# A change to a kernel

A Trainium2 kernel in raw Bass. Each change is traced through the code before it is run; then its result is given, and at the end why.

## The inputs

From the reference program:

~~~python
D_MODEL = 1024
BATCH = 1
SEQ = 512
DEPTH = 1
DEC_BATCH = 1
DEC_SEQ = 1024
PAST_LEN = 128
H_RET = 8
DK_RET = 64
DV_RET = 64
RET_CHUNK = 128
H_MLA = 4
MLA_Q_RANK = 256
MLA_KV_RANK = 128
MLA_NOPE = 128
MLA_ROPE = 64
MLA_V = 128
Q_BLOCK = 128
ROPE_BASE = 10000.0
D_MIX = H_RET * DV_RET + H_MLA * MLA_V
D_IN = 2 * H_RET * DK_RET + 2 * H_RET * DV_RET + MLA_Q_RANK + MLA_KV_RANK + MLA_ROPE
N_GROUPS = 4
EXPERTS_PER_GROUP = 8
N_EXPERTS = N_GROUPS * EXPERTS_PER_GROUP
TOP_K = 2
D_EXPERT = 512
MOE_BLOCK = 128
EPS = 1e-6
kernel_name = 'hymba_retnet_mla_hmoe_encoder'
_drawn_inputs = setup_inputs
def setup_inputs(seed: int = 0) -> dict:
    key = jax.random.key(seed)
    ks = jax.random.split(key, 20)
    f32 = jnp.float32
    nrm = lambda k, shape, scale: jax.random.normal(k, shape, f32) * scale
    base_decay = -(5.0 + jnp.arange(H_RET, dtype=f32)) * math.log(2.0)
    return {
        'x_prompt': nrm(ks[0], (BATCH, SEQ, D_MODEL), 1.0),
        'x_sample': nrm(ks[1], (DEC_BATCH, DEC_SEQ, D_MODEL), 1.0),
        'g_mix': 1.0 + nrm(ks[2], (DEPTH, D_MODEL), 0.01),
        'w_in': nrm(ks[3], (DEPTH, D_MODEL, D_IN), D_MODEL ** -0.5),
        'ret_log_decay': base_decay[None, None, :] + nrm(ks[4], (DEPTH, 2, H_RET), 0.1),
        'ret_gn_g': 1.0 + nrm(ks[5], (DEPTH, H_RET * DV_RET), 0.01),
        'mla_q_norm_g': 1.0 + nrm(ks[6], (DEPTH, MLA_Q_RANK), 0.01),
        'w_q_up': nrm(ks[7], (DEPTH, MLA_Q_RANK, H_MLA * (MLA_NOPE + MLA_ROPE)), MLA_Q_RANK ** -0.5),
        'mla_kv_norm_g': 1.0 + nrm(ks[8], (DEPTH, MLA_KV_RANK), 0.01),
        'w_kv_up': nrm(ks[9], (DEPTH, MLA_KV_RANK, H_MLA * (MLA_NOPE + MLA_V)), MLA_KV_RANK ** -0.5),
        'w_out': nrm(ks[10], (DEPTH, D_MIX, D_MODEL), D_MIX ** -0.5),
        'g_ffn': 1.0 + nrm(ks[11], (DEPTH, D_MODEL), 0.01),
        'w_router_group': nrm(ks[12], (DEPTH, D_MODEL, N_GROUPS), D_MODEL ** -0.5),
        'w_router_expert': nrm(ks[13], (DEPTH, D_MODEL, N_EXPERTS), D_MODEL ** -0.5),
        'w_exp_gate': nrm(ks[14], (DEPTH, N_EXPERTS, D_MODEL, D_EXPERT), D_MODEL ** -0.5),
        'w_exp_up': nrm(ks[15], (DEPTH, N_EXPERTS, D_MODEL, D_EXPERT), D_MODEL ** -0.5),
        'w_exp_down': nrm(ks[16], (DEPTH, N_EXPERTS, D_EXPERT, D_MODEL), D_EXPERT ** -0.5),
        'g_final': 1.0 + nrm(ks[17], (D_MODEL,), 0.01),
    }
def setup_inputs(seed=0):
    import zlib
    import numpy as np
    out = dict(_drawn_inputs(seed))
    spreads = {}
    factors = {'g_mix': 3.03,
     'ret_gn_g': 5.763,
     'mla_q_norm_g': 8.0,
     'mla_kv_norm_g': 7.256,
     'g_ffn': 3.097,
     'g_final': 5.744}
    for name, (base, spread) in spreads.items():
        noise = np.random.default_rng([zlib.crc32(name.encode()), seed]).standard_normal(out[name].shape)
        drawn = base * np.exp(spread * noise) if base else spread * noise
        out[name] = __import__('jax').numpy.asarray(drawn.astype(out[name].dtype))
    for name, factor in factors.items():
        out[name] = (out[name] * factor).astype(out[name].dtype)
    return out
~~~

## The kernel

This version passes the check below. Parts that the changes do not touch are left out, as marked.

~~~python
from contextlib import ExitStack
import numpy as np
import concourse.bass as bass
from concourse import mybir
F32 = mybir.dt.float32
F32R = mybir.dt.float32r
BF16 = mybir.dt.bfloat16
I32 = mybir.dt.int32
U32 = mybir.dt.uint32
ALU = mybir.AluOpType
ACT = mybir.ActivationFunctionType
AX = mybir.AxisListType
P = 128
D = 1024
KD = D // P
SEQS = ((0, 4), (4, 8))
TILES = 12
TOK = TILES * P
HR, DR = 8, 64
# ... lines 20 to 27 left out
class Steps:
    def __init__(self, eng, sem, per):
        self.eng, self.sem, self.per, self.base, self.n = eng, sem, per, 0, 0
    def begin(self, i):
        self.base, self.n = i * self.per, 0
    def end(self):
        assert self.n == self.per, (self.n, self.per)
    def done(self, ins):
# ... lines 36 to 43 left out
    for half in (0, 1):
        body(0, half, False)
    with eng.Fori(1, tiles // 2 - 1) as r:
        for half in (0, 1):
            body(r, half, False)
    for half in (0, 1):
        body(tiles // 2 - 1, half, half == 1)
def settle_waits(eng, tick):
    eng.sem_inc(tick, 1)
def three_passes(pe, out, st_hi, st_lo, mv_hi, mv_lo, first, last):
    pe.matmul(out, st_hi, mv_hi, start=first, stop=False)
    pe.matmul(out, st_hi, mv_lo, start=False, stop=False)
    return pe.matmul(out, st_lo, mv_hi, start=False, stop=last)
def phase_sems(nc, ctx):
    sems = []
    def clear():
# ... lines 60 to 66 left out
def phase_project(nc, x_all, w_in, g_mix, g_q, g_kv, rope, ident_d, log_decay, gn_g, dist_d, index_d, span_d, mid, mixT):
    with ExitStack() as ctx:
        def sb(name, shape, dt=F32):
            return ctx.enter_context(nc.sbuf_tensor("a_" + name, shape, dt))
        sems = phase_sems(nc, ctx)
        def sem(name):
            return phase_sem(nc, sems, "a_" + name)
        N = TILES
        NST = 6
        HW = DR // 2
        w_hi, w_lo = sb("w_hi", [P, 3, KD, 512], F32R), sb("w_lo", [P, 3, KD, 512], F32R)
        x_sb = sb("x_sb", [P, 2, D])
        xT_hi, xT_lo = sb("xT_hi", [P, 2, D], F32R), sb("xT_lo", [P, 2, D], F32R)
        late = sb("late", [P, NST, 512])
# ... lines 81 to 90 left out
        ident = sb("ident", [P, P])
# ... lines 92 to 101 left out
        gate = [late[:, i] for i in range(2)]
# ... lines 103 to 122 left out
        s_whi, s_wlo = sem("whi"), sem("wlo")
        s_x = [sem("x0"), sem("x1")]
        s_xt, s_hi, s_lo = sem("xt"), sem("hi"), sem("lo")
# ... lines 126 to 138 left out
        s_pg, s_gate, s_gate2 = sem("pg"), sem("gate"), sem("gate2")
# ... lines 140 to 144 left out
        for first, tiles in SEQS:
# ... lines 146 to 156 left out
        def _(sp):
# ... lines 158 to 163 left out
            def load_w(m):
                k, cols, _, _, raw = piece(m)
# ... lines 166 to 219 left out
        def _(pool):
            nc.gpsimd.memset(eps[:], EPS).then_inc(s_eps, 1)
            w_v = w_in.rearrange("(p k) n -> p k n", k=KD)
            for m in range(2 * KD, 5 * KD):
                k, cols, _, _, raw = piece(m)
# ... lines 225 to 248 left out
        def _(pe):
# ... lines 250 to 258 left out
            def project(g, n, out, ks):
                w = COLS[g][1]
                for k in ks:
                    if n == (0 if g in (V, K) else N):
                        pe.wait_ge(s_wlo, g * KD + k + 1)
                    rows = slice(k * P, (k + 1) * P)
# ... lines 265 to 282 left out
            def scores(t, odd):
# ... lines 284 to 292 left out
                rows = slice(odd * DR, (odd + 1) * DR)
                for pair in range(HR // 2):
                    cols = slice(pair * P, (pair + 1) * P)
# ... lines 296 to 563 left out
        def _(dve):
            def lo_of_x(n):
                for b in range(2):
                    cols = slice(b * 512, (b + 1) * 512)
# ... lines 568 to 623 left out
            def scan(t, part):
# ... lines 625 to 627 left out
                for i in due:
                    _, rows, a, b = scan_steps[i]
# ... lines 630 to 784 left out
W_QN, W_KT, W_VT, W_QR, W_CAT = 0, 1024, 1536, 2048, 2560
def phase_latent(nc, mid, w_cat, w_out, rope, ident_d, mixT, w_fold):
    SCALE = float(NOPE + ROPE) ** -0.5
    BLK = TILES // 4
    with ExitStack() as ctx:
        def sb(name, shape, dt=F32):
            return ctx.enter_context(nc.sbuf_tensor("c_" + name, shape, dt))
        sems = phase_sems(nc, ctx)
        def sem(name):
            return phase_sem(nc, sems, "c_" + name)
        ident = sb("ident", [P, P])
        angles = sb("angles", [P, TILES, 2, DR])
        work = sb("work", [P, 4096])
        w_hi, w_lo = sb("w_hi", [P, W_CAT], F32R), sb("w_lo", [P, W_CAT], F32R)
# ... lines 799 to 806 left out
        nmax, total, share = (sb(n, [P, 2]) for n in ("nmax", "total", "share"))
# ... lines 808 to 822 left out
        s_whi, s_wlo, s_ohi, s_olo = sem("whi"), sem("wlo"), sem("ohi"), sem("olo")
# ... lines 824 to 830 left out
        s_s, s_peak, s_exp, s_share, s_pn = sem("s"), sem("peak"), sem("exp"), sem("share"), sem("pn")
# ... lines 832 to 836 left out
        NU = len(units)
        halves = [SEQS[s][1] // 4 for s, _, _, _ in units]
        done = [sum(halves[:u]) for u in range(NU + 1)]
# ... lines 840 to 873 left out
        def _(pe):
# ... lines 875 to 892 left out
            def queries(b):
                pe.wait_ge(s_mlo, 2)
                cols = slice(b * 512, (b + 1) * 512)
# ... lines 896 to 904 left out
            def rotary(n):
                pe.wait_ge(s_wlo, 2)
                pe.wait_ge(s_vhi if n % 2 == 0 else s_vlo, n // 2 + 1)
                for j in range(2):
                    for k in range(2):
                        cols = slice((2 * n + j) * P, (2 * n + j + 1) * P)
# ... lines 911 to 928 left out
            def fold(h):
# ... lines 930 to 933 left out
                rows = slice(W_VT + h * P, W_VT + (h + 1) * P)
                for c in range(2):
                    cols = slice(c * 512, (c + 1) * 512)
# ... lines 937 to 961 left out
            def scores(u):
                s, h, b, j = units[u]
                first, tiles = SEQS[s]
# ... lines 965 to 988 left out
            def weigh(g):
                s, h, b = groups[g]
                first, tiles = SEQS[s]
# ... lines 992 to 1010 left out
        def _(act):
            act.wait_ge(s_w, 16)
            nc.scalar.copy(w_hi[:, 0:W_VT], w_raw[:, 0:W_VT]).then_inc(s_whi, 1)
            def split_tile(t):
                act.wait_ge(s_ct[t % 3], 16 * (t // 3 + 1))
                cols = slice(t * P, (t + 1) * P)
                x3 = stage[t % 3].rearrange("p (k i) -> p k i", k=4)
                nc.scalar.copy(cq_hi[:, :, cols], x3[:, 0:2, :])
                nc.scalar.copy(key_hi[:, :, cols], x3[:, 2:4, :]).then_inc(s_chi, 1)
# ... lines 1020 to 1023 left out
            def take_values(b):
                act.wait_ge(s_v, 2 * b + 1)
                nc.scalar.copy(v_hi[:, 4 * b:4 * b + 4, :].rearrange("p t d -> p (t d)"), po[:]).then_inc(s_vhi, 1)
# ... lines 1027 to 1042 left out
            def split_out(h):
# ... lines 1044 to 1048 left out
                nc.scalar.copy(w_hi[:, 0:1024], o_raw[h % 2]).then_inc(s_ohi, 1)
# ... lines 1050 to 1059 left out
            nc.scalar.activation(w_hi[:, W_QR:W_CAT], w_raw[:, W_QR:W_CAT], ACT.Copy, scale=SCALE).then_inc(s_whi, 1)
# ... lines 1061 to 1107 left out
            def take_hi(u):
                g, j = u // 4, u % 4
                for i, c in enumerate(banks(u)):
                    act.wait_ge(s_pt, done[u] + i + 1)
# ... lines 1112 to 1116 left out
            def take_out(g):
# ... lines 1118 to 1122 left out
                nc.scalar.copy(oT[:, g % 2, :], po[:]).then_inc(s_oev, 1)
# ... lines 1124 to 1132 left out
        def _(dve):
            nc.vector.memset(key_lo[DR:P, 1, :].bitcast(F32), 0.0).then_inc(s_zero, 1)
            dve.wait_ge(s_whi, 1)
            nc.vector.tensor_tensor(w_lo[:, 0:W_VT], w_raw[:, 0:W_VT], w_hi[:, 0:W_VT].bitcast(F32),
                                    ALU.subtract).then_inc(s_wlo, 1)
            def split_tile(t):
                dve.wait_ge(s_chi, t + 1)
                cols = slice(t * P, (t + 1) * P)
# ... lines 1141 to 1145 left out
                nc.vector.tensor_tensor(key_lo[0:DR, 1, cols], x3[0:DR, 3, :], key_hi[0:DR, 1, cols].bitcast(F32),
                                        ALU.subtract).then_inc(s_clo, 1)
            def take_m(c):
                cols = slice(c * 512, (c + 1) * 512)
                dve.wait_ge(s_mhi, c + 1)
                nc.vector.scalar_tensor_tensor(out=m_lo[:, cols], in0=pt[:, cols], scalar=SCALE,
                                               in1=m_hi[:, cols].bitcast(F32), op0=ALU.mult,
                                               op1=ALU.subtract).then_inc(s_mlo, 1)
# ... lines 1154 to 1157 left out
            def take_queries(b):
                for h in range(HM):
                    cols = slice(b * 512, (b + 1) * 512)
                    dve.wait_ge(s_qhi, HM * b + h + 1)
                    nc.vector.tensor_tensor(q_lo[:, h, cols], ps[h // 2][:, (h % 2) * 512:(h % 2 + 1) * 512],
                                            q_hi[:, h, cols].bitcast(F32), ALU.subtract).then_inc(s_qlo, 1)
# ... lines 1164 to 1180 left out
            def rot_lo(n):
                dve.wait_ge(s_rhi, n + 1)
                hi, lo = (rot[:, n % 2, :, :, a * DR:(a + 1) * DR] for a in range(2))
                nc.vector.tensor_tensor(lo, lo, hi, ALU.subtract).then_inc(s_rlo, 1)
            def split_out(h):
                dve.wait_ge(s_ohi, h + 1)
                nc.vector.tensor_tensor(w_lo[:, 0:1024], o_raw[h % 2], w_hi[:, 0:1024].bitcast(F32),
                                        ALU.subtract).then_inc(s_olo, 1)
# ... lines 1189 to 1194 left out
            nc.vector.scalar_tensor_tensor(out=w_lo[:, W_QR:W_CAT], in0=w_raw[:, W_QR:W_CAT], scalar=SCALE,
                                           in1=w_hi[:, W_QR:W_CAT].bitcast(F32), op0=ALU.mult,
                                           op1=ALU.subtract).then_inc(s_wlo, 1)
# ... lines 1198 to 1234 left out
            def normalize(u):
# ... lines 1236 to 1238 left out
                nc.vector.reciprocal(share[:, one], total[:, one]).then_inc(s_share, 1)
                dve.wait_ge(s_share, u + 1)
                if u >= 2:
                    dve.wait_ge(s_pt, done[u - 1])
                nc.vector.tensor_scalar(pn_sb[u % 2][:, 0:S], p_sb[u % 2][:, 0:S], share[:, one], None,
                                        ALU.mult).then_inc(s_pn, 1)
            def take_lo(u):
                j = u % 4
                for i, c in enumerate(banks(u)):
                    dve.wait_ge(s_phi, done[u] + i + 1)
                    nc.vector.tensor_tensor(pT3_lo[:, 4 * i:4 * i + 4, j * P:(j + 1) * P],
                                            pt[:, c * 512:(c + 1) * 512].rearrange("p (k i) -> p k i", k=4),
                                            pT3_hi[:, 4 * i:4 * i + 4, j * P:(j + 1) * P].bitcast(F32),
                                            ALU.subtract).then_inc(s_plo, 1)
# ... lines 1253 to 1261 left out
NE, NG, EPG = 32, 4, 8
FE = 512
ROWS = TILES * P
MORE = 2 * ROWS // (P + 1)
AHEAD = 5
NBLK = NE + MORE + AHEAD
NEVER = 1.0e30
NOWHERE = 1 << 20
def phase_mix(nc, mixT, x_all, w_out, w_fold, g_ffn, w_rg, w_re, ident_d, route_d, blocks_d, x_mid, h_rows, table,
              gates, blocks, n_pairs, s_tick, s_tock, raw, s_raw0, w_exp, shares):
    with ExitStack() as ctx:
        def sb(name, shape, dt=F32):
            return ctx.enter_context(nc.sbuf_tensor("d_" + name, shape, dt))
        sems = phase_sems(nc, ctx)
        def sem(name):
            return phase_sem(nc, sems, "d_" + name)
        ident = sb("ident", [P, P])
        route = sb("route", [P, 2 * NE + 2 * P])
        e_id, e_grp = route[:, 0:NE], route[:, NE:2 * NE]
        before, ones = route[:, 2 * NE:2 * NE + P], route[:, 2 * NE + P:]
        stage = sb("stage", [P, 3, D])
        w_hi, w_lo = sb("w_hi", [P, KD, D], F32R), sb("w_lo", [P, KD, D], F32R)
# ... lines 1284 to 1288 left out
        x2, h_sb, hT = sb("x2", [P, 2, D]), sb("h_sb", [P, 2, D]), sb("hT", [P, D])
# ... lines 1290 to 1308 left out
        who, gone, base = (sb(n, [P, MORE + AHEAD]) for n in ("who", "gone", "base"))
# ... lines 1310 to 1312 left out
        pp = ctx.enter_context(nc.psum_tensor("d_pp", [P, 512], F32))
        s_const, s_init, s_zero = sem("const"), sem("init"), sem("zero")
        s_raw = [sem(f"raw{i}") for i in range(3)]
        s_whi, s_wlo = sem("whi"), sem("wlo")
        s_in, s_xr = ([sem(f"{n}{i}") for i in range(2)] for n in ("in", "xr"))
        s_mhi, s_mlo, s_po, s_x2, s_sq, s_root, s_rstd, s_h = (
            sem(n) for n in ("mhi", "mlo", "po", "x2", "sq", "root", "rstd", "h"))
        s_ht, s_htev, s_r, s_rev, s_hot, s_pp, s_spot = (sem(n) for n in ("ht", "htev", "r", "rev", "hot", "pp", "spot"))
# ... lines 1321 to 1326 left out
        def _(sp):
            sp.dma_start(ident[:], ident_d).then_inc(s_const, 16)
# ... lines 1329 to 1332 left out
            sp.dma_start(blocks[:].rearrange("p a n -> p (a n)"), blocks_d).then_inc(s_const, 16)
# ... lines 1334 to 1336 left out
            for k in range(KD):
                if k >= 3:
                    sp.wait_ge(s_wlo, k - 2)
# ... lines 1340 to 1357 left out
        def _(pool):
# ... lines 1359 to 1370 left out
            pool.dma_start(table.rearrange("(p n) a -> p (n a)", p=P), empty[:]).then_inc(s_tab[1], 16)
            pool.dma_start(x_mid[TILES], x_all[0]).then_inc(s_spare, 16)
            pool.wait_ge(s_tab[1], 16)
            def tile(r, half, last):
                t = 2 * r + half
                pool.wait_ge(s_x2, t + 1)
                settle_waits(pool, s_tick)
                pool.dma_start(x_mid[t], x2[:, half, :]).then_inc(s_keep[half], 16)
                pool.wait_ge(s_h, t + 1)
                settle_waits(pool, s_tick)
                pool.dma_start(h_rows[t], h_sb[:, half, :]).then_inc(s_keep[half], 16)
                if not (isinstance(t, int) and t == 0):
                    enter(t - 1, 1 - half)
            def enter(t, half):
                pool.wait_ge(s_spot, t + 1)
                settle_waits(pool, s_tick)
                for c in range(2):
                    pool.indirect_dma_start(out=table, out_offset=bass.IndirectOffsetOnAxis(
                        ap=spot_i[:, half, c:c + 1], axis=0), in_=entry[:, half, c, :],
                        in_offset=None).then_inc(s_tab[half], 16)
# ... lines 1391 to 1393 left out
            settle_waits(pool, s_tick)
# ... lines 1395 to 1401 left out
        def _(pe):
            pe.wait_ge(s_const, 96)
            def project(t, half):
                pe.wait_ge(s_mlo, t + 1)
                pe.wait_ge(s_x2, t - 1 if not isinstance(t, int) else max(0, t - 1))
                for b in range(2):
                    for k in range(KD):
                        if isinstance(t, int) and t == 0 and b == 0:
                            pe.wait_ge(s_wlo, k + 1)
                        rows = slice(k * P, (k + 1) * P)
# ... lines 1412 to 1416 left out
            def place_in_queue(t):
                pe.wait_ge(s_hot, t + 1)
                pe.matmul(pp[:, 0:NE], before, hot[:, 2, :], start=True, stop=False)
                pe.matmul(pp[:, 0:NE], ones, seen[:], start=False, stop=True).then_inc(s_pp, 1)
            def tile(r, half, last):
# ... lines 1422 to 1424 left out
                pe.wait_ge(s_h, t + 1)
                pe.wait_ge(s_htev, 2 * t)
                for b in range(2):
# ... lines 1428 to 1430 left out
                    ins.then_inc(s_ht, 1)
# ... lines 1432 to 1442 left out
            pe.matmul(pp[:, 0:NE], ones, seen[:], start=True, stop=True).then_inc(s_count, 1)
        @block.scalar
        def _(act):
            def split(t, r, half):
                act.wait_ge(s_in[half], 16 * (r + 1))
                act.wait_ge(s_po, t - 1 if not isinstance(t, int) else max(0, t - 1))
                nc.scalar.copy(mT_hi[:, half, :], mx[:, half, :]).then_inc(s_mhi, 1)
            split(0, 0, 0)
            for k in range(KD):
                act.wait_ge(s_raw[k % 3], 16 * (k // 3 + 1))
                nc.scalar.copy(w_hi[:, k, :], stage[:, k % 3, :]).then_inc(s_whi, 1)
            split(1, 0, 1)
            act.wait_ge(s_init, 1)
            def tile(r, half, last):
# ... lines 1457 to 1464 left out
                for b in range(2):
                    act.wait_ge(s_ht, 2 * t + b + 1)
                    act.wait_ge(s_r, t)
                    nc.scalar.copy(hT[:, b * 512:(b + 1) * 512], pt[:, b * 512:(b + 1) * 512]).then_inc(s_htev, 1)
# ... lines 1469 to 1473 left out
        def _(dve):
# ... lines 1475 to 1478 left out
            def split(t, half):
                dve.wait_ge(s_mhi, t + 1)
                nc.vector.tensor_tensor(mT_lo[:, half, :], mx[:, half, :], mT_hi[:, half, :].bitcast(F32),
                                        ALU.subtract).then_inc(s_mlo, 1)
            split(0, 0)
            for k in range(KD):
                dve.wait_ge(s_whi, k + 1)
                nc.vector.tensor_tensor(w_lo[:, k, :], stage[:, k % 3, :], w_hi[:, k, :].bitcast(F32),
                                        ALU.subtract).then_inc(s_wlo, 1)
# ... lines 1488 to 1490 left out
            def queue(t, half, again):
# ... lines 1492 to 1499 left out
                queue_steps.chain(nc.vector.scalar_tensor_tensor(out=spot[:], in0=ef[:], scalar=float(ROWS),
# ... lines 1501 to 1508 left out
            def tile(r, half, last):
# ... lines 1510 to 1518 left out
                nc.vector.scalar_tensor_tensor(out=h_sb[:, half, :], in0=x2[:, half, :], scalar=rstd[:, 0:1],
                                               in1=g_row[:], op0=ALU.mult, op1=ALU.mult).then_inc(s_h, 1)
                if not (isinstance(r, int) and r == TILES // 2 - 1):
                    split(t + 2, half)
                if not (isinstance(t, int) and t == 0):
                    queue(t - 1, 1 - half, not (isinstance(t, int) and t == 1))
# ... lines 1525 to 1527 left out
                settle_waits(dve, s_tock)
                steps.chain(nc.vector.max(g8max[:], g8[:]))
                settle_waits(dve, s_tock)
# ... lines 1531 to 1533 left out
                nc.vector.tensor_tensor(lem[:], pr[:, NG:NG + NE], mask[:], ALU.mult).then_inc(s_rev, 1)
                dve.wait_ge(s_rev, t + 1)
                steps.chain(nc.vector.tensor_scalar(pen[:], mask[:], 1.0, NEVER, ALU.subtract, ALU.mult))
                steps.chain(nc.vector.tensor_tensor(lem[:], lem[:], pen[:], ALU.add))
                settle_waits(dve, s_tock)
                steps.chain(nc.vector.max(e8[:], lem[:]))
                settle_waits(dve, s_tock)
# ... lines 1541 to 1555 left out
            nc.vector.tensor_tensor(gx[:], glog[:], gm[:].unsqueeze(2).broadcast_to([P, TILES, NG]), ALU.subtract)
            nc.vector.tensor_tensor(gd[:], elog[:, :, 1], elog[:, :, 0], ALU.subtract).then_inc(s_gexp, 1)
# ... lines 1558 to 1566 left out
            tail.chain(nc.vector.tensor_scalar(many_i[:], pp[:, 0:NE], 1.0, 1.0, ALU.max, ALU.subtract))
            tail.chain(nc.vector.tensor_scalar(many_i[:], many_i[:], 7, None, ALU.logical_shift_right))
            tail.chain(nc.vector.tensor_copy(many[:], many_i[:]))
            tail.chain(nc.vector.tensor_tensor_scan(incl[:], ones[:, 0:NE], many[:], 0.0, ALU.mult, ALU.add))
            shape = [P, MORE + AHEAD, NE]
            tail.chain(nc.vector.tensor_tensor(upto[:], incl[:].unsqueeze(1).broadcast_to(shape),
                                               step_no[:].unsqueeze(2).broadcast_to(shape), ALU.is_le))
            nc.vector.tensor_reduce(who[:], upto[:], AX.X, ALU.add)
            tail.chain(nc.vector.tensor_tensor(uses[:], upto[:], many[:].unsqueeze(1).broadcast_to(shape), ALU.mult))
            nc.vector.tensor_reduce(gone[:], uses[:], AX.X, ALU.add)
            tail.chain(nc.vector.tensor_scalar(who[:], who[:], float(NE - 1), None, ALU.min))
            tail.chain(nc.vector.tensor_tensor(base[:], step_no[:], gone[:], ALU.subtract))
            tail.chain(nc.vector.tensor_scalar(base[:], base[:], 1.0, float(P), ALU.add, ALU.mult))
            tail.chain(nc.vector.scalar_tensor_tensor(out=base[:], in0=who[:], scalar=float(ROWS), in1=base[:],
                                                      op0=ALU.mult, op1=ALU.add))
            nc.vector.tensor_copy(blocks[:, 0, NE:], who[0:1, :])
            nc.vector.tensor_scalar(blocks[:, 1, NE:], base[0:1, :], float(NE * ROWS - P), None, ALU.min)
            tail.chain(nc.vector.tensor_scalar(many_i[:, 0:1], incl[:, NE - 1:NE], float(NE + 1), None, ALU.add))
            tail.chain(nc.vector.tensor_scalar(many_i[:, 0:1], many_i[:, 0:1], 1, None, ALU.logical_shift_right))
            nc.vector.tensor_copy(n_pairs[:, 0:1], many_i[0:1, 0:1])
            tail.chain(nc.vector.tensor_scalar(n_pairs[:, 1:2], many_i[0:1, 0:1], -1.0, None, ALU.add))
def raw_span(j):
    return slice(2048 * (j % 2), 2048 * (j % 2 + 1))
def phase_experts(nc, w_exp, ident_d, h_rows, table, shares, blocks, n_pairs, s_tick, raw, s_raw, x_mid, g_final,
                  out):
    KF = FE // P
    with ExitStack() as ctx:
        def sb(name, shape, dt=F32):
            return ctx.enter_context(nc.sbuf_tensor("e_" + name, shape, dt))
        sems = phase_sems(nc, ctx)
        def sem(name):
            return phase_sem(nc, sems, "e_" + name)
# ... lines 1599 to 1611 stand in the diff
        x_sum = [raw[:, t // 4, (t % 4) * D:(t % 4 + 1) * D] for t in range(TILES)]
        junk = act_g[:].bitcast(BF16)
        pg, pu = (ctx.enter_context(nc.psum_tensor(f"e_{n}", [P, 512], F32)) for n in ("pg", "pu"))
        px = ctx.enter_context(nc.psum_tensor("e_px", [P, 1024], F32))
        ph = ctx.enter_context(nc.psum_tensor("e_ph", [P, 512], F32))
        py = ctx.enter_context(nc.psum_tensor("e_py", [P, 1024], F32))
# ... lines 1618 to 1626 stand in the diff
        s_xmid = [sem(f"xmid{j}") for j in range(6)]
        s_sq, s_root, s_rstd, s_out, s_kept = (sem(n) for n in ("sq", "root", "rstd", "out", "kept"))
        block = ctx.enter_context(nc.Block())
        span = raw_span
        def pair_count(eng):
            return eng.value_load(n_pairs[0:1, 0:1], min_val=NE // 2, max_val=(NE + MORE + 1) // 2)
        def each_block(eng, body):
            for half in range(2):
                body(0, half)
            with eng.Fori(1, pair_count(eng)) as r:
                for half in range(2):
                    body(r, half)
        @block.sync
# ... lines 1640 to 1655 stand in the diff
            for j in range(6):
                sp.dma_start(raw[:, j // 2, span(j)].rearrange("p (t n) -> p t n", t=2),
                             x_mid[2 * j:2 * j + 2].rearrange("t p n -> p t n")).then_inc(s_xmid[j], 16)
            for t in range(TILES):
                sp.wait_ge(s_out, t + 1)
                sp.dma_start(out[t], x_sum[t]).then_inc(s_kept, 16)
            sp.wait_ge(s_kept, 16 * TILES)
# ... lines 1663 to 1710 stand in the diff
            def transpose_rows(b, half):
                for j in range(4):
# ... lines 1713 to 1754 stand in the diff
        def _(act):
            def split(j, n):
                act.wait_ge(s_raw[j], 16 * (n + 1))
                free_after(act, j, n)
                nc.scalar.copy(w_hi[:, j // 2, span(j)], raw[:, j // 2, span(j)]).then_inc(s_whi[j], 1)
            def rows_hi(n):
# ... lines 1761 to 1790 stand in the diff
                act.wait_ge(s_rstd, t)
                one = slice(t, t + 1)
                nc.scalar.activation(junk, x_sum[t], ACT.Square, accum_out=ssq[:, one]).then_inc(s_sq, 1)
                act.wait_ge(s_sq, t + 1)
                nc.scalar.activation(root[:, one], ssq[:, one], ACT.Sqrt, bias=eps[:],
                                     scale=1.0 / D).then_inc(s_root, 1)
        @block.vector
        def _(dve):
            def split(j, n):
                dve.wait_ge(s_whi[j], n + 1)
                nc.vector.tensor_tensor(w_lo[:, j // 2, span(j)], raw[:, j // 2, span(j)],
                                        w_hi[:, j // 2, span(j)].bitcast(F32), ALU.subtract).then_inc(s_wlo[j], 1)
            def rows_lo(n):
                for b in range(2):
                    cols = slice(b * 512, (b + 1) * 512)
# ... lines 1806 to 1837 stand in the diff
                dve.wait_ge(s_root, t + 1)
                nc.vector.reciprocal(rstd[:, one], root[:, one]).then_inc(s_rstd, 1)
                dve.wait_ge(s_rstd, t + 1)
                nc.vector.scalar_tensor_tensor(out=x_sum[t], in0=x_sum[t], scalar=rstd[:, one], in1=g_row[:],
                                               op0=ALU.mult, op1=ALU.mult).then_inc(s_out, 1)
def tables():
# ... lines 1844 to 1850 left out
    return {
        "rope": rope.reshape(TILES, P, 2, DR).astype(np.float32),
        "ident": np.eye(P, dtype=np.float32),
# ... lines 1854 to 1857 left out
        "route": np.concatenate([np.broadcast_to(np.arange(NE), (P, NE)),
                                 np.broadcast_to(np.arange(NE) // EPG, (P, NE)),
                                 (j < i), np.ones((P, P))], 1).astype(np.float32),
        "blocks": np.concatenate([np.arange(NE), np.zeros(MORE + AHEAD), np.arange(NE) * ROWS,
                                  np.zeros(MORE + AHEAD)])[None, :].astype(np.int32),
# ... lines 1863 to 1873 left out
def build(nc, d, out):
# ... lines 1875 to 1880 left out
    h_rows = scratch("h_rows", (ROWS, D))
    shares = scratch("shares", (2 * ROWS, 1))
    table = scratch("table", (NE * ROWS, 2), I32)
    with ExitStack() as ctx:
        s_tick, s_tock = (ctx.enter_context(nc.semaphore(n)) for n in ("tick", "tock"))
        phase_project(nc, d["x"], d["w_in"], d["g_mix"], d["g_q"], d["g_kv"], d["rope"], d["ident"], d["log_decay"],
                      d["gn_g"], d["dist"], d["index"], d["spans"], mid, mixT)
        phase_latent(nc, mid, d["w_cat"], d["w_out"], d["rope"], d["ident"], mixT, w_fold)
        gates = ctx.enter_context(nc.sbuf_tensor("gates", [P, TILES, 2], F32))
        blocks = ctx.enter_context(nc.sbuf_tensor("blocks", [1, 2, NBLK], I32))
        n_pairs = ctx.enter_context(nc.sbuf_tensor("n_pairs", [1, 2], I32))
        raw = ctx.enter_context(nc.sbuf_tensor("raw", [P, 3, 4096], F32))
        s_raw = [ctx.enter_context(nc.semaphore(f"raw{j}")) for j in range(6)]
        w_exp = [d[n].rearrange("e (p k) n -> e p (k n)", p=P) for n in ("w_gate", "w_up", "w_down")]
        phase_mix(nc, mixT, d["x"], d["w_out"], w_fold, d["g_ffn"], d["w_rg"], d["w_re"], d["ident"], d["route"],
                  d["blocks"], x_mid, h_rows.rearrange("(t p) n -> t p n", p=P), table, gates, blocks, n_pairs,
                  s_tick, s_tock, raw, s_raw, w_exp, shares)
        phase_experts(nc, w_exp, d["ident"], h_rows, table, shares, blocks, n_pairs, s_tick, raw, s_raw, x_mid,
# ... lines 1899 to 1914 left out
    cut = SEQS[0][1] * P
    return y[:, :cut], y[:, cut:]
~~~

## The check

Each version is built for the chip and then run in the instruction-level simulator with its race detector on. The run must end, and the outputs must be finite and agree with the reference within bounds. A version can fail by a data race, a semaphore race, a deadlock, NaN or inf, wrong values, a read of memory that it has not written, or a refusal by the build. The simulator fills memory that was never written with NaN and refuses most reads of bytes that still belong to an earlier tile.

## Change 1, to the kernel above

~~~diff
--- before.py
+++ after.py
@@ -1599,13 +1599,12 @@
         ident = sb("ident", [P, P])
         w_hi, w_lo = sb("w_hi", [P, 3, 4096], F32R), sb("w_lo", [P, 3, 4096], F32R)
         who = [sb(f"who{i}", [P, 2], I32) for i in range(2)]
-        code = [sb(f"code{i}", [P, 1], I32) for i in range(2)]
+        code = [sb(f"code{i}", [P, 2], I32) for i in range(2)]
         xg = [sb(f"xg{i}", [P, D]) for i in range(2)]
         xT_hi, xT_lo = sb("xT_hi", [P, D], F32R), sb("xT_lo", [P, D], F32R)
         act_g, h_sb = sb("act_g", [P, FE]), sb("h_sb", [P, FE])
         hT_hi, hT_lo = sb("hT_hi", [P, FE], F32R), sb("hT_lo", [P, FE], F32R)
         y_sb = [sb(f"y_sb{i}", [P, D]) for i in range(2)]
-        part = [sb(f"part{i}", [P, 1]) for i in range(2)]
         gate = [sb(f"gate{i}", [P, 1]) for i in range(2)]
         g_row, eps = sb("g_row", [P, D]), sb("eps", [P, 1])
         ssq, root, rstd = sb("ssq", [P, TILES]), sb("root", [P, TILES]), sb("rstd", [P, TILES])
@@ -1618,9 +1617,10 @@
         s_const = sem("const")
         s_whi = [sem(f"whi{j}") for j in range(6)]
         s_wlo = [sem(f"wlo{j}") for j in range(6)]
-        s_code = sem("code")
         s_xt, s_xhi, s_xlo = sem("xt"), sem("xhi"), sem("xlo")
-        s_who, s_xg, s_store = ([sem(f"{n}{i}") for i in range(2)] for n in ("who", "xg", "store"))
+        s_who, s_xg, s_code, s_share, s_store = ([sem(f"{n}{i}") for i in range(2)]
+                                                 for n in ("who", "xg", "code", "share", "store"))
+        s_clear = sem("clear")
         s_gate, s_up, s_silu, s_h, s_ht, s_hhi, s_hlo = (sem(n) for n in ("gate", "up", "silu", "h", "ht", "hhi", "hlo"))
         s_y, s_ya, s_yd = sem("y"), sem("ya"), sem("yd")
         s_eps = sem("eps")
@@ -1640,16 +1640,24 @@
         def _(sp):
             sp.dma_start(ident[:], ident_d).then_inc(s_const, 16)
             sp.dma_start(g_row[:], g_final.partition_broadcast(P)).then_inc(s_const, 16)
-            def load(r, half):
-                n = 2 * r + half
-                if isinstance(r, int) and n == 0:
-                    return
-                e = n if isinstance(r, int) else sp.value_load(blocks[0:1, 0, bass.ds(n, 1)], min_val=0,
-                                                               max_val=NE - 1)
-                for j in range(6):
+            def load(n, e, pieces):
+                for j in pieces:
                     sp.wait_ge(s_wlo[j], n)
                     sp.dma_start(raw[:, j // 2, span(j)], w_exp[j // 2][e][:, span(j)]).then_inc(s_raw[j], 16)
-            each_block(sp, load)
+            def expert(n):
+                return n if isinstance(n, int) else sp.value_load(blocks[0:1, 0, bass.ds(n, 1)], min_val=0,
+                                                                  max_val=NE - 1)
+            def step(r, half):
+                n = 2 * r + half
+                if isinstance(r, int):
+                    if n:
+                        load(n, n, range(4))
+                else:
+                    load(n, expert(n), range(4))
+                    load(n - 1, expert(n - 1), (4, 5))
+            each_block(sp, step)
+            last = sp.value_load(n_pairs[0:1, 1:2], min_val=0, max_val=(NE + MORE + 1) // 2)
+            load(2 * last + 1, expert(2 * last + 1), (4, 5))
             pairs_done = pair_count(sp)
             for half in range(2):
                 sp.wait_ge(s_store[half], 16 * pairs_done)
@@ -1663,48 +1671,58 @@
         @block.gpsimd
         def _(pool):
             x_rows = x_mid.rearrange("t p n -> (t p) n")
-            def gather(n, r, half, base):
+            def start_of(n):
+                if isinstance(n, int):
+                    return n * ROWS
+                return pool.value_load(blocks[0:1, 1, bass.ds(n, 1)], min_val=0, max_val=NE * ROWS - P)
+            def list_rows(half, base):
                 pool.dma_start(who[half][:], table[bass.ds(base, P), :]).then_inc(s_who[half], 16)
+            def gather_rows(r, half):
                 pool.wait_ge(s_who[half], 16 * (r + 1))
-                pool.wait_ge(s_xt, 2 * n - 2 if not (isinstance(r, int) and r == 0) else 0)
                 settle_waits(pool, s_tick)
                 pool.indirect_dma_start(out=xg[half][:], out_offset=None, in_=h_rows,
                                         in_offset=bass.IndirectOffsetOnAxis(ap=who[half][:, 0:1], axis=0),
                                         bounds_check=ROWS - 1, oob_is_err=False).then_inc(s_xg[half], 16)
-                pool.indirect_dma_start(out=part[half][:], out_offset=None, in_=shares,
-                                        in_offset=bass.IndirectOffsetOnAxis(ap=who[half][:, 1:2], axis=0),
-                                        bounds_check=2 * ROWS - 1, oob_is_err=False).then_inc(s_xg[half], 16)
-            for half in range(2):
-                nc.gpsimd.memset(part[half][:], 0.0)
-                nc.gpsimd.memset(xg[half][:], 0.0).then_inc(s_code, 1)
-            pool.wait_ge(s_code, 2)
-            for half in range(2):
-                gather(half, 0, half, half * ROWS)
-            def step(r, half):
-                n = 2 * r + half
-                if isinstance(r, int):
-                    ahead = (n + 2) * ROWS
-                else:
-                    ahead = pool.value_load(blocks[0:1, 1, bass.ds(n + 2, 1)], min_val=0, max_val=NE * ROWS - P)
-                pool.wait_ge(s_xg[half], 32 * (r + 1))
-                pool.wait_ge(s_store[half], 16 * r)
+            def gather_shares(r, half):
+                pool.wait_ge(s_code[half], 16 * (r + 1))
                 settle_waits(pool, s_tick)
-                nc.gpsimd.tensor_copy(code[half][:], who[half][:, 0:1])
-                nc.gpsimd.tensor_copy(gate[half][:], part[half][:]).then_inc(s_code, 1)
-                pool.wait_ge(s_code, n + 3)
-                settle_waits(pool, s_tick)
-                gather(n + 2, r + 1, half, ahead)
+                pool.indirect_dma_start(out=gate[half][:], out_offset=None, in_=shares,
+                                        in_offset=bass.IndirectOffsetOnAxis(ap=code[half][:, 1:2], axis=0),
+                                        bounds_check=2 * ROWS - 1, oob_is_err=False).then_inc(s_share[half], 16)
+            def add_rows(n, half):
                 pool.wait_ge(s_ya, n + 1)
                 pool.wait_ge(s_yd, n + 1)
-                if half:
-                    pool.wait_ge(s_store[0], 16 * (r + 1))
-                else:
-                    pool.wait_ge(s_store[1], 16 * r)
                 settle_waits(pool, s_tick)
                 pool.indirect_dma_start(out=x_rows, out_offset=bass.IndirectOffsetOnAxis(ap=code[half][:, 0:1], axis=0),
                                         in_=y_sb[half][:], in_offset=None, bounds_check=ROWS + P - 1,
                                         oob_is_err=True, compute_op=ALU.add).then_inc(s_store[half], 16)
+            for half in range(2):
+                nc.gpsimd.memset(gate[half][:], 0.0)
+                nc.gpsimd.memset(xg[half][:], 0.0).then_inc(s_clear, 1)
+            pool.wait_ge(s_clear, 2)
+            for half in range(2):
+                list_rows(half, half * ROWS)
+            for half in range(2):
+                gather_rows(0, half)
+            def step(r, half):
+                n = 2 * r + half
+                pool.wait_ge(s_xg[half], 16 * (r + 1))
+                list_rows(half, start_of(n + 2))
+                pool.wait_ge(s_store[half], 16 * r)
+                settle_waits(pool, s_tick)
+                pool.dma_start(code[half][:], table[bass.ds(start_of(n), P), :]).then_inc(s_code[half], 16)
+                pool.wait_ge(s_xt, 2 * n + 2)
+                gather_rows(r + 1, half)
+                gather_shares(r, half)
+                if isinstance(r, int):
+                    if half:
+                        add_rows(0, 0)
+                else:
+                    add_rows(n - 1, 1 - half)
             each_block(pool, step)
+            last = pool.value_load(n_pairs[0:1, 1:2], min_val=0, max_val=(NE + MORE + 1) // 2)
+            pool.wait_ge(s_store[0], 16 * last + 16)
+            add_rows(2 * last + 1, 1)
         @block.tensor
         def _(pe):
             pe.wait_ge(s_const, 32)
@@ -1713,42 +1731,54 @@
                     k = 4 * b + j
                     ins = pe.transpose(px[:, k * P:(k + 1) * P], xg[half][:, k:D:KD], ident[:])
                 ins.then_inc(s_xt, 1)
-            pe.wait_ge(s_xg[0], 32)
-            transpose_rows(0, 0)
-            transpose_rows(1, 0)
-            def step(r, half):
-                n = 2 * r + half
-                pe.wait_ge(s_xlo, 2 * (n + 1))
-                for m, (acc, done) in enumerate(((pg, s_gate), (pu, s_up))):
-                    if m == 0:
-                        pe.wait_ge(s_h, n)
-                    for k in range(KD):
-                        if k % 4 == 0:
-                            pe.wait_ge(s_wlo[2 * m + k // 4], n + 1)
-                        rows, cols = slice(k * P, (k + 1) * P), slice(k * FE, (k + 1) * FE)
-                        ins = three_passes(pe, acc[:], xT_hi[:, rows], xT_lo[:, rows], w_hi[:, m, cols],
-                                           w_lo[:, m, cols], k == 0, k == KD - 1)
-                    ins.then_inc(done, 1)
-                pe.wait_ge(s_xg[1 - half], 32 * (r + half + 1))
-                transpose_rows(0, 1 - half)
-                pe.wait_ge(s_h, n + 1)
-                pe.wait_ge(s_hlo, n)
-                for k in range(KF):
-                    ins = pe.transpose(ph[:, k * P:(k + 1) * P], h_sb[:, k:FE:KF], ident[:])
-                ins.then_inc(s_ht, 1)
-                transpose_rows(1, 1 - half)
-                pe.wait_ge(s_hlo, n + 1)
-                pe.wait_ge(s_ya, n)
-                pe.wait_ge(s_yd, n)
-                for k in range(KF):
+            def take_in(m, acc, n):
+                for k in range(KD):
+                    if k % 4 == 0:
+                        pe.wait_ge(s_wlo[2 * m + k // 4], n + 1)
+                    rows, cols = slice(k * P, (k + 1) * P), slice(k * FE, (k + 1) * FE)
+                    ins = three_passes(pe, acc[:], xT_hi[:, rows], xT_lo[:, rows], w_hi[:, m, cols],
+                                       w_lo[:, m, cols], k == 0, k == KD - 1)
+                return ins
+            def give_out(n, ks):
+                if 0 in ks:
+                    pe.wait_ge(s_hlo, n + 1)
+                    pe.wait_ge(s_ya, n)
+                    pe.wait_ge(s_yd, n)
+                for k in ks:
                     if k % 2 == 0:
                         pe.wait_ge(s_wlo[4 + k // 2], n + 1)
                     for b in range(2):
                         rows, cols = slice(k * P, (k + 1) * P), slice(k * D + b * 512, k * D + (b + 1) * 512)
                         ins = three_passes(pe, py[:, b * 512:(b + 1) * 512], hT_hi[:, rows], hT_lo[:, rows],
                                            w_hi[:, 2, cols], w_lo[:, 2, cols], k == 0, k == KF - 1)
-                ins.then_inc(s_y, 1)
+                return ins
+            def turn_hidden(n):
+                pe.wait_ge(s_h, n + 1)
+                pe.wait_ge(s_hlo, n)
+                for k in range(KF):
+                    ins = pe.transpose(ph[:, k * P:(k + 1) * P], h_sb[:, k:FE:KF], ident[:])
+                ins.then_inc(s_ht, 1)
+            pe.wait_ge(s_xg[0], 16)
+            transpose_rows(0, 0)
+            transpose_rows(1, 0)
+            def step(r, half):
+                n = 2 * r + half
+                pe.wait_ge(s_xlo, 2 * (n + 1))
+                pe.wait_ge(s_h, n)
+                take_in(0, pg, n).then_inc(s_gate, 1)
+                take_in(1, pu, n).then_inc(s_up, 1)
+                pe.wait_ge(s_xg[1 - half], 16 * (r + half + 1))
+                transpose_rows(0, 1 - half)
+                transpose_rows(1, 1 - half)
+                if isinstance(r, int) and n == 0:
+                    turn_hidden(0)
+                else:
+                    give_out(n - 1, (0, 1))
+                    turn_hidden(n)
+                    give_out(n - 1, (2, 3)).then_inc(s_y, 1)
             each_block(pe, step)
+            last = pe.value_load(n_pairs[0:1, 1:2], min_val=0, max_val=(NE + MORE + 1) // 2)
+            give_out(2 * last + 1, range(KF)).then_inc(s_y, 1)
         def free_after(eng, j, n):
             eng.wait_ge((s_gate, s_up, s_y)[j // 2], n)
         @block.scalar
@@ -1761,30 +1791,39 @@
                 for b in range(2):
                     act.wait_ge(s_xt, 2 * n + b + 1)
                     nc.scalar.copy(xT_hi[:, b * 512:(b + 1) * 512], px[:, b * 512:(b + 1) * 512]).then_inc(s_xhi, 1)
-            def take_y(n, half):
+            def take_y(n, r, half):
                 act.wait_ge(s_y, n + 1)
-                act.wait_ge(s_code, n + 3)
+                act.wait_ge(s_share[half], 16 * (r + 1))
+                act.wait_ge(s_store[half], 16 * r)
                 nc.scalar.activation(y_sb[half][:, 0:512], py[:, 0:512], ACT.Copy,
                                      scale=gate[half][:, 0:1]).then_inc(s_ya, 1)
-            rows_hi(0)
+            def late(n, first):
+                split(4, n)
+                split(5, n)
+                act.wait_ge(s_ht, n + 1)
+                if not first:
+                    act.wait_ge(s_y, n)
+                nc.scalar.copy(hT_hi[:], ph[:]).then_inc(s_hhi, 1)
             def step(r, half):
                 n = 2 * r + half
                 split(0, n)
                 split(1, n)
+                rows_hi(n)
                 split(2, n)
                 split(3, n)
-                if not (isinstance(r, int) and n == 0):
-                    take_y(n - 1, 1 - half)
+                if isinstance(r, int):
+                    if n:
+                        late(0, True)
+                else:
+                    take_y(n - 2, r - 1, half)
+                    late(n - 1, False)
                 act.wait_ge(s_gate, n + 1)
                 nc.scalar.activation(act_g[:], pg[:], ACT.Silu).then_inc(s_silu, 1)
-                split(4, n)
-                split(5, n)
-                act.wait_ge(s_ht, n + 1)
-                nc.scalar.copy(hT_hi[:], ph[:]).then_inc(s_hhi, 1)
-                rows_hi(n + 1)
             each_block(act, step)
             last = act.value_load(n_pairs[0:1, 1:2], min_val=0, max_val=(NE + MORE + 1) // 2)
-            take_y(2 * last + 1, 1)
+            take_y(2 * last, last, 0)
+            late(2 * last + 1, False)
+            take_y(2 * last + 1, last, 1)
             act.wait_ge(s_eps, 1)
             for t in range(TILES):
                 act.wait_ge(s_xmid[t // 2], 16)
@@ -1806,32 +1845,43 @@
                     dve.wait_ge(s_xhi, 2 * n + b + 1)
                     nc.vector.tensor_tensor(xT_lo[:, cols], px[:, cols], xT_hi[:, cols].bitcast(F32),
                                             ALU.subtract).then_inc(s_xlo, 1)
-            def take_y(n, half):
+            def take_y(n, r, half):
                 dve.wait_ge(s_y, n + 1)
-                dve.wait_ge(s_code, n + 3)
+                dve.wait_ge(s_share[half], 16 * (r + 1))
+                dve.wait_ge(s_store[half], 16 * r)
                 nc.vector.tensor_scalar(y_sb[half][:, 512:1024], py[:, 512:1024], gate[half][:, 0:1], None,
                                         ALU.mult).then_inc(s_yd, 1)
             nc.vector.memset(eps[:], EPS).then_inc(s_eps, 1)
-            rows_lo(0)
+            def hidden(n):
+                dve.wait_ge(s_silu, n + 1)
+                dve.wait_ge(s_up, n + 1)
+                nc.vector.tensor_tensor(h_sb[:], act_g[:], pu[:], ALU.mult).then_inc(s_h, 1)
+            def late(n):
+                dve.wait_ge(s_hhi, n + 1)
+                nc.vector.tensor_tensor(hT_lo[:], ph[:], hT_hi[:].bitcast(F32), ALU.subtract).then_inc(s_hlo, 1)
+                split(4, n)
+                split(5, n)
             def step(r, half):
                 n = 2 * r + half
                 split(0, n)
                 split(1, n)
+                if not (isinstance(r, int) and n == 0):
+                    hidden(n - 1)
+                rows_lo(n)
                 split(2, n)
                 split(3, n)
-                if not (isinstance(r, int) and n == 0):
-                    take_y(n - 1, 1 - half)
-                split(4, n)
-                dve.wait_ge(s_silu, n + 1)
-                dve.wait_ge(s_up, n + 1)
-                nc.vector.tensor_tensor(h_sb[:], act_g[:], pu[:], ALU.mult).then_inc(s_h, 1)
-                dve.wait_ge(s_hhi, n + 1)
-                nc.vector.tensor_tensor(hT_lo[:], ph[:], hT_hi[:].bitcast(F32), ALU.subtract).then_inc(s_hlo, 1)
-                split(5, n)
-                rows_lo(n + 1)
+                if isinstance(r, int):
+                    if n:
+                        late(0)
+                else:
+                    take_y(n - 2, r - 1, half)
+                    late(n - 1)
             each_block(dve, step)
             last = dve.value_load(n_pairs[0:1, 1:2], min_val=0, max_val=(NE + MORE + 1) // 2)
-            take_y(2 * last + 1, 1)
+            hidden(2 * last + 1)
+            take_y(2 * last, last, 0)
+            late(2 * last + 1)
+            take_y(2 * last + 1, last, 1)
             dve.wait_ge(s_const, 32)
             for t in range(TILES):
                 one = slice(t, t + 1)
~~~

### Trace

1. Hunks in order.
 - Hunk 1: `code[i]` becomes [P, 2] I32 and `part` goes.
 - Hunk 2: `s_code` becomes a pair; a pair `s_share` and a single `s_clear` are added.
 - Hunk 3 (SP): pieces 0-3 of block n load in step n, pieces 4,5 of n-1 after them, with a tail load.
 - Hunk 4 (Pool): the list is read twice, into `who` and later `code`; shares are gathered straight into `gate`; `add_rows` is one block late, with a tail.
 - Hunk 5 (PE): `give_out(n-1)` runs in step n, split (0,1)/(2,3) around `turn_hidden(n)`, banks `py`, `ph`.
 - Hunk 6 (ACT): `rows_hi(n)` in step n, `take_y(n-2)`, `late(n-1)`, silu of n.
 - Hunk 7 (DVE): `hidden(n-1)`, `rows_lo(n)`, `take_y(n-2)`, `late(n-1)`, tails.

2. SP. Step 0 loads nothing; block 0 is loaded before this phase, as the old early return also assumed. Step 1 loads 0-3 of block 1. Step 2 (r=1) loads 0-3 of block 2, then 4,5 of block 1 after `s_wlo[4] >= 1`, which DVE's `late(0)` gives in its step 1. The last trip N-1 loads 4,5 of N-2; the tail loads 4,5 of 2*last+1 = N-1. Each piece of each block is loaded once, in order, so `16 * (n + 1)` on `s_raw[j]` matches. With MORE = 3072 // 129 = 23 and NBLK = 60, the largest tail index is 2*28+1 = 57, inside `blocks`.

3. Pool lists. Could `list_rows` overwrite `who` under a gather? `s_xg[half] >= 16 * (r + 1)` means the gather that used `who[half]` landed; then block n+2's list raises `s_who[half]` to 16(r+2), what `gather_rows(r + 1, half)` awaits. Now only one DMA increments `s_xg[half]` per block, and every wait changed from 32 to 16 units: Pool's, PE's `s_xg[0], 16`, and `16 * (r + half + 1)` (n=0: xg[1] at 16; n=1: xg[0] at 32). Nothing uses the old 32.

4. `xg` overwrite: the gather of n+2 waits `s_xt >= 2n+2`, both transposes of n. Closed. The last gathers (N, N+1) are unused; transposes of N still run and only fill `px`, which nobody reads after.

5. `code` and `gate`. For n=2: `s_store[0] >= 16` says the add of block 0 finished, so its offsets in `code[0]` and its `y_sb[0]` are read. That add waited `s_ya` and `s_yd` >= 1, so both engines have finished with `gate[0]`. The share gather of block 0 is also finished, since `take_y` waited `s_share`. So the new `code` DMA and the new `gate` gather are ordered after every earlier user. The gather waits `s_code[half] >= 16 * (r + 1)`, with one code DMA in flight per half. Columns: 0 for the rows, 1 for the shares, as with `who`. Padding out of bounds leaves `gate` old: first the memset 0, later a finite value, as `part` did. The gate memset carries no increment, but the xg memset behind it on the same engine does. The Trainium skill warns that Q7 cores are not barred between Pool instructions, though completion of an instruction waits for all eight cores; each core handles its own shares in order, so the later completion covers the former on every core.

6. Accumulating adds. The Trainium skill's DMA page says an accumulate beside another access of the same bytes can lose it, so adds must be serial. The removed `if half` waits are the concern. Step n waits `s_store[half] >= 16 * r`, all adds of this half through n-2, then issues add n-1. Step 1: add 0. Step 2: store[0] >= 16, then add 1. Step 3: store[1] >= 16, then add 2. Tail: `s_store[0] >= 16 * last + 16` is add N-2, then add N-1. The serial order holds. The totals are 16*pairs on each, what SP awaits before reading `x_mid`.

7. PE inputs. `take_in(0, pg, n)` waits `s_xlo >= 2(n+1)` and `s_h >= n`: hidden(n-1) is over, so `pg` and `pu` are free. Is `pu` covered without its own wait? Hidden reads it and PE waited `s_h` just before. `rows_hi(n)` overwrites xT_hi while take_in(n-1) might still read: it awaits transposes of n, issued after both take_in(n-1), and the tensor page gives matmuls program-order completion. `rows_lo` follows `s_xhi`.

8. PE outputs. `give_out(n-1, (0,1))` waits `s_hlo >= n`, `s_ya` and `s_yd` >= n-1. `start` is only at k=0 and `stop` only at k=3. Between the halves only `ph` is written, a different bank, so the open groups in `py`'s two banks keep their bits. The tail call with `range(KF)` includes 0 and so waits. `turn_hidden(n)` waits `s_hlo >= n`, meaning `ph` of n-1 is consumed.

9. `hT_hi` of n overwrites what give_out(n-1) reads; `late(n, False)` waits `s_y >= n`. For block 0, nothing came before. `hT_lo` follows `s_hhi`. Pieces 4,5 of w_hi wait `s_y >= n` in `free_after`; w_lo follows through `s_whi`. `h_sb` of n is written after `s_up >= n+1`, which PE gives after turn_hidden(n-1). `act_g` of n follows `s_gate >= n+1`, behind PE's `s_h >= n`.

10. Cycle question, middle trip. PE step n stops in turn_hidden(n) for `s_h >= n+1`, given by DVE in step n+1 after splits 0,1 of n+1. These need ACT step n+1's first two splits (gate n+1, already given) and SP's pieces 0,1 of n+1 (`s_wlo[0] >= n+1`, DVE step n). SP reaches step n+1 after loading 4,5 of n-1, which waits `s_wlo[4] >= n-1`, from DVE step n-1. DVE also needs silu n+1, at the end of ACT step n. That step's `late(n-1)` needs `s_ht >= n` (PE step n-1) and `s_y >= n-1` (PE step n-1). No cycle.

11. Pool in the loop. Pool step n stops at add n-1 for `s_ya >= n`, which comes in ACT step n+1. ACT there needs transposes of n+1 (PE step n), whose gather was issued in Pool step n-1; `s_y >= n` from PE step n; the share of n-1 from Pool step n-1; and store n-3 from Pool step n-2. None wants Pool beyond step n. Code and shares of n are also issued before the stop.

12. First and last trips. Step 0: splits 0-3, rows, gate, silu; PE waits `s_h >= 1`, given by DVE step 1. Step 1 runs `late(0)`, and PE give_out(0) waits ya 0. Step 2 does take_y(0, 0, 0), wanting share[0] 16 and store 0. End: PE step N-1 needs h N, from DVE's tail `hidden(2*last+1)` placed first; take_y(N-2) then needs y N-1 from PE; late(N-1) gives hlo N; PE's tail needs ya N-1, given by take_y(N-2) before late; take_y(N-1) wants share[1] at 16(last+1), from Pool step N-1. Pool's stop there is add N-2, satisfied by take_y(N-2). It drains.

13. Final part. `raw` is reused after both stores; their chain goes through y, hence wlo of pieces 4,5. `junk` aliases `act_g`, last read by hidden(N-1), before the last `s_y` that ACT awaited. Closed.

14. `list_rows` in a step follows a wait and a value_load with no `settle_waits`, whereas the code load has one. The printed body only increments a tick; the initial list read in the old code also followed a plain wait without it. The wait sits earlier in Pool's instruction stream, so order does not rest on the tick. Each semaphore has one writer at a time: `s_who`, `s_code`, `s_share`, `s_store` increments in flight are separated by steps 3, 5 and 6. SBUF does not grow: +8 bytes for `code`, -8 for `part`. New operands are I32 offset columns and register waits like existing ones.

15. Weighing: no fault was met. The riskiest access is the gather into `gate[half]`, beside the late add reading `code[half]`; it is closed by `pool.wait_ge(s_store[half], 16 * r)`, which also keeps the adds serial. The remaining risk lies in the long cross-engine skew and builder details. The forecast is a pass.

Verdict before the run: it passes the check (chance of passing: 87 in 100).

### Result

The version passed the check. It also gave the right result on a Trainium2 chip.

## Why change 1 passed

A near version failed with a data race:

~~~text
RaceCondition: Single-core race (core 0)
READ(s_x_mid) without proper synchronization with prior op WRITE(s_x_mid) that updates e_store0 to 256, but this READ only waited on e_store0 >= 240 since its last clear or decrement (40 increments before that are not counted). Both are SDMA packets (numbered per (queue, engine) ring, over the whole run, in the order their producers registered them): prior is packet #249 on SWDGE queue 0 (qPoolDynamic) engine 1; current is packet #250 on SWDGE queue 0 (qPoolDynamic) engine 0: different SDMA engines of one queue, and nothing but a waited semaphore orders packets across engines. Remedy: wait the [cut]
[cut]
~~~

From that version to this one:

~~~diff
--- before.py
+++ after.py
@@ -1722,4 +1722,5 @@
             each_block(pool, step)
             last = pool.value_load(n_pairs[0:1, 1:2], min_val=0, max_val=(NE + MORE + 1) // 2)
+            pool.wait_ge(s_store[0], 16 * last + 16)
             add_rows(2 * last + 1, 1)
         @block.tensor
~~~

The most fragile place is the accumulation into `x_mid`: each `add_rows` reads rows and writes them back later, and two blocks may name the same token rows. Inside the loop, step n waits `pool.wait_ge(s_store[half], 16 * r)`, which covers add n-2, before issuing add n-1, so only one add is in flight.

The tail has no such step. The last trip's two waits reach only 16 * last on each half; it then issues the add of block 2*last on half 0, and `add_rows(2 * last + 1, 1)` follows. The line `pool.wait_ge(s_store[0], 16 * last + 16)` orders them.

The near version lacks exactly that line. Its message says the prior write takes `e_store0` to 256 while the read waited only for 240. With last = 15, 240 is 16 * 15, the last loop wait, and 256 is 16 * 15 + 16, the missing one. The message does not name the instructions; the pair is likely the adds of blocks 30 and 31. The packets sit on engines 1 and 0 of one queue. The deciding rule stands in the message and in the Trainium skill's DMA page: only a waited semaphore orders DMAs across engines, and an accumulate loses a write that lands in between.

The trace in hindsight. The forecast was right. Step 6 decided it: it walked the adds as 0, 1, 2, then N-2 and N-1, and named `s_store[0] >= 16 * last + 16`, the line whose absence raced.

Step 2 is false in "the largest tail index is 2*28+1 = 57": `n_pairs` column 1 is the pair count minus one, so with at most 28 pairs last is 27 and the index 55. 57 is only what the declared `max_val` permits; both fit in NBLK = 60.

Step 15 ranks the gather into `gate[half]` as riskiest, though the tail add is the weaker place. Step 14 leans on builder behaviour for `list_rows` without `settle_waits`; the result settles that doubt for the checker. The run also settles the cycle questions of steps 10 to 12.

To carry over. When accumulating DMAs are delayed by one block in a software pipeline, check that the add peeled off after the loop waits for the loop's last add on the other semaphore, since the wait that ordered them inside the loop is not repeated there.
